# A change to a kernel

A Trainium2 kernel in Tile for eight cores. Each change is traced through the code before it is run; then its result is given, and at the end why.

## The inputs

From the reference program:

~~~python
D_MODEL = 1024
BATCH = 1
SEQ = 512
DEPTH = 1
NSA_WIDTH = D_MODEL // 2
POOL_WIDTH = D_MODEL // 4
SGU_WIDTH = D_MODEL // 4
MIX_WIDTH = NSA_WIDTH + POOL_WIDTH + SGU_WIDTH
NSA_HEADS = 8
NSA_KV_GROUPS = 2
HEADS_PER_GROUP = NSA_HEADS // NSA_KV_GROUPS
HEAD_DIM = NSA_WIDTH // NSA_HEADS
KV_WIDTH = NSA_KV_GROUPS * HEAD_DIM
GATE_WIDTH = NSA_HEADS * 3
CMP_STRIDE = 16
CMP_LEN = 2 * CMP_STRIDE
CMP_HIDDEN = 2 * HEAD_DIM
SEL_BLOCK = 64
SEL_TOPK = 16
N_LOCAL_SEL = 2
SEL_RATIO = SEL_BLOCK // CMP_STRIDE
SEL_AGG = (1.0, 2.0, 2.0, 2.0, 1.0)
FORCE_SCORE = 1e9
WINDOW = 512
Q_BLOCK = 128
REL_BUCKETS = 32
REL_MAX_DIST = 1024
POOL_WINDOWS = (2, 4, 8, 16)
POOL_GROUPS = len(POOL_WINDOWS)
POOL_CH = POOL_WIDTH // POOL_GROUPS
SGU_GROUPS = 4
SGU_CH = SGU_WIDTH // SGU_GROUPS
SGU_CHUNK = 128
IN_WIDTHS = (NSA_WIDTH, KV_WIDTH, KV_WIDTH, KV_WIDTH, KV_WIDTH, KV_WIDTH, KV_WIDTH,
             GATE_WIDTH, POOL_WIDTH, SGU_WIDTH, SGU_WIDTH)
MEM_LEN = 256
def setup_float32(seed: int = 0) -> dict:
    key = jax.random.key(0)
    ks = iter(jax.random.split(key, 40))
    def nrm(shape, scale):
        return jax.random.normal(next(ks), shape, F32) * scale
    def gain(shape):
        return 1.0 + 0.1 * jax.random.normal(next(ks), shape, F32)
    L, D, H2 = DEPTH, D_MODEL, 2 * FFN_HIDDEN
    return {
        'x': nrm((BATCH, SEQ, D), 1.0),
        'mem': nrm((BATCH, MEM_LEN, D), 1.0),
        'rel_bias': nrm((REL_BUCKETS, NSA_HEADS), 0.2),
        'mix_norm_pre': gain((L, D)),
        'mix_norm_post': gain((L, D)),
        'w_in': nrm((L, D, IN_WIDTH), D ** -0.5),
        'cmp_pos': nrm((L, 2, CMP_LEN, HEAD_DIM), 0.1),
        'cmp_w1': nrm((L, 2, CMP_LEN, HEAD_DIM, CMP_HIDDEN), (CMP_LEN * HEAD_DIM) ** -0.5),
        'cmp_b1': nrm((L, 2, CMP_HIDDEN), 0.01),
        'cmp_w2': nrm((L, 2, CMP_HIDDEN, HEAD_DIM), CMP_HIDDEN ** -0.5),
        'cmp_b2': nrm((L, 2, HEAD_DIM), 0.01),
        'pool_w': nrm((L, POOL_GROUPS, POOL_CH, POOL_CH), POOL_CH ** -0.5),
        'pool_scale': gain((L, POOL_WIDTH)),
        'sgu_norm_g': gain((L, SGU_WIDTH)),
        'sgu_norm_b': nrm((L, SGU_WIDTH), 0.01),
        'sgu_w': nrm((L, SGU_GROUPS, SGU_CHUNK, SGU_CHUNK), SGU_CHUNK ** -0.5),
        'sgu_b': gain((L, SGU_GROUPS, SGU_CHUNK)),
        'w_out': nrm((L, MIX_WIDTH, D), MIX_WIDTH ** -0.5),
        'mem_norm_pre': gain((L, D)),
        'mem_norm_kv': gain((L, D)),
        'mem_norm_post': gain((L, D)),
        'w_mq': nrm((L, D, D), D ** -0.5),
        'w_mk': nrm((L, D, D), D ** -0.5),
        'w_mv': nrm((L, D, D), D ** -0.5),
        'w_mo': nrm((L, D, D), D ** -0.5),
        'ffn_norm_pre': gain((L, D)),
        'ffn_norm_post': gain((L, D)),
        'w_up': nrm((L, D, H2), D ** -0.5),
        'conv_w': nrm((L, CONV_WIDTH, H2), CONV_WIDTH ** -0.5),
        'conv_b': nrm((L, H2), 0.01),
        'w_down': nrm((L, FFN_HIDDEN, D), FFN_HIDDEN ** -0.5),
    }
def setup_float32(seed=0):
    import zlib
    import numpy as np
    out = dict(_drawn_inputs(seed))
    spreads = {}
    factors = {'cmp_b1': 23.272, 'cmp_b2': 8.0, 'sgu_norm_b': 8.0, 'conv_b': 8.0}
    for name, (base, spread) in spreads.items():
        noise = np.random.default_rng([zlib.crc32(name.encode()), seed]).standard_normal(out[name].shape)
        drawn = base * np.exp(spread * noise) if base else spread * noise
        out[name] = __import__('jax').numpy.asarray(drawn.astype(out[name].dtype))
    for name, factor in factors.items():
        out[name] = (out[name] * factor).astype(out[name].dtype)
    return out
def setup_inputs():
    return {k: jnp.asarray(v).astype(jnp.bfloat16) for k, v in setup_float32(0).items()}
~~~

## The kernel

This version passes the check below. Parts that the changes do not touch are left out, as marked.

~~~python
import numpy as np
import ml_dtypes
from concourse import mybir
import concourse.bass as bass
F32 = mybir.dt.float32
BF = mybir.dt.bfloat16
AF = mybir.ActivationFunctionType
ALU = mybir.AluOpType
AX = mybir.AxisListType
GROUPS = [list(range(8))]
NEG = -1.0e30
EPS = 1e-6
WINS = (2, 4, 8, 16)
ORDER = (
    "pc S31 kvc S32 S21 R31 S22 R32 HK X31 sr R21 sx X32 dw R22 xw0 bx xw1 gw0 S11 g1 S12 X21 R11 Z1 V2 "
    "g2 g3 V0 vs2 g4 V1 vs0 gw1 kc vs1 V3 R12 kv vs3 Z1 sc S01 S02 cT ge X22 W0 R02 R01 cX ge1 C3 C2 X11 "
    "cC X12 Z2 T21 T31 X02 T30 X01 C1 T20 E30 W1 C0 E20 E21 E31 T10 gl T00 tc E00 P30 P20 pb P31 P21 P00 "
    "E10 pd bn ws tE dT P10 wT gz ln oP ms po mr xo oE vn pe md xT Z4 pm mp0 mS mp1 y0 mg1 mp2 mp3 mg2 y1 "
    "mg3 mg0 q1 u1 kk u2 n1 kA kq r1 vx ks "
).split()
def input_shard_spec():
    c = ("core_a", "core_b", "hbm")
    return {
        "rel_bias": (None, c),
        "w_mk": (None, None, c),
        "w_mv": (None, None, c),
    }
def _bf(a):
    return np.ascontiguousarray(a.astype(np.float32)).astype(ml_dtypes.bfloat16)
def _bucket(d):
    if d < 16:
        return d
    th = [16, 21, 27, 35, 46, 59, 77, 99, 128, 166, 216, 280, 363, 470]
    return 16 + sum(d >= t for t in th) - 1
# ... lines 35 to 70 left out
def kernel(tc, ins, outs):
# ... lines 72 to 78 left out
    scratch = nc.dram_tensor("revscr", [128, 640], BF)
    ET = mybir.EngineType
    est = contextlib.ExitStack()
    with tc.sbuf_pool(name="sb", bufs=1) as sb, \
            tc.tile_pool(name="ps", bufs=8, space=bass.MemoryType.PSUM) as psp, \
            tc.manual_schedule(engines={ET.PE, ET.Activation, ET.DVE, ET.SP, ET.Pool}):
        eb = est.enter_context(tc.sbuf_pool(name="eb", bufs=1))
        def bank(name):
            return psp.tile([128, 512], F32, tag="b", name=name)
        mm = nc.tensor.matmul
        act = nc.scalar.activation
        V = nc.vector
        G = nc.gpsimd
        paced = []
        def load(out, in_, depth=0):
            inst = nc.sync.dma_start(out=out, in_=in_)
            if depth and len(paced) >= depth:
                tc.add_manual_dep(inst.ins, paced[-depth].ins.name,
                                  mybir.DependencyInfo(mybir.DependencyClass.Sync, mybir.DependencyReason.DATA), reason="paced loads")
            if depth:
                paced.append(inst)
            return inst
# ... lines 101 to 106 left out
        ca = sb.tile([128, 128], BF, name="ca")
        ident = ca[:]
        cb = sb.tile([128, 384], BF, name="cb")
        pairs = cb[:, 0:128]
        esel = cb[0:4, 128:384]
        veca = sb.tile([8, 128], BF, name="veca")
        vec = sb.tile([128, 128], BF, name="vec")
        xt01 = eb.tile([128, 2, 1024], BF, tag="xs", name="xt01")
        xt = [xt01[:, i, :] for i in range(2)] + [eb.tile([128, 1024], BF, name=f"xt{i}") for i in range(2, 4)]
        wA = eb.tile([128, 8, 4, 64], BF, name="wA")
        wV = eb.tile([128, 8, 131], BF, name="wV")
        wQ = eb.tile([128, 8, 64], BF, name="wQ")
        w1 = eb.tile([128, 32, 128], BF, name="w1")
        rb0 = sb.tile([33, 1], BF, name="rb0")
        oh = eb.tile([33, 640], BF, name="oh")
        vm = sb.tile([128, 4], F32, name="vm")
        pos = sb.tile([32, 2, 64], BF, name="pos")
        w2 = sb.tile([128, 2, 64], BF, name="w2")
        b2v = sb.tile([1, 64], BF, name="b2v")
        xw = eb.tile([128, 1024], BF, name="xw")
        tab = eb.tile([128, 320], BF, name="tab")
        wP = eb.tile([128, 8, 768], BF, name="wP")
        mt = eb.tile([128, 2, 1024], BF, name="mt")
        wmk = eb.tile([128, 8, 128], BF, name="wmk")
        wmv = eb.tile([128, 8, 128], BF, name="wmv")
        wsl = eb.tile([64, 4, 128], BF, name="wsl")
        bs = sb.tile([4, 64], BF, name="bs")
        pw = sb.tile([128, 2, 64], BF, name="pw")
        sgb = eb.tile([128, 2, 256], BF, name="sgb")
        wos = sb.tile([128, 4, 1024], BF, name="wos")
        won = sb.tile([128, 4, 1024], BF, name="won")
        wmq = sb.tile([128, 8, 1024], BF, name="wmq", tag="wmq")
        wmo = sb.tile([128, 8, 1024], BF, name="wmo")
        cv = sb.tile([8, 352], BF, name="cv")
        gfin = sb.tile([128, 512], BF, name="gfin")
        mkall = sb.tile([128, 8, 256], BF, name="mkall")
        mvall = sb.tile([128, 8, 256], BF, name="mvall")
        oall = sb.tile([128, 8, 64], BF, name="oall")
        h3all = [sb.tile([128, 8, 4, 64], BF, name=f"h3all{h}") for h in range(2)]
        actall = [sb.tile([128 if j < 2 else 96, 8, 64], BF, name=f"actall{j}") for j in range(3)]
        fin = [sb.tile([128, 8, 256], BF, name=f"fin{j}") for j in range(2)]
# ... lines 148 to 154 left out
        def kvcols(j):
            return win[:, bass.ds(g * 64 + (512 + j * 128), 64)].rearrange("(k p) d -> p k d", p=128)
# ... lines 157 to 160 left out
        gkv = sb.tile([128, 8], BF, name="gkv")
# ... lines 162 to 169 left out
        def loads_b():
# ... lines 171 to 175 left out
            for h in range(2):
                for a in range(2):
                    load(w1[a * 64:(a + 1) * 64, h * 16:(h + 1) * 16, :], ins["cmp_w1"][0, a, h * 16:(h + 1) * 16].rearrange("l d h -> d l h"), 4)
            for n, j in enumerate([3, 5]):
                load(wV[:, :, n * 64:(n + 1) * 64], kvcols(j))
# ... lines 181 to 203 left out
        ones = sb.tile([128, 128], BF, name="ones")
        V.memset(ones[:], 1.0)
        warm = sb.tile([128, 512], BF, name="warm")
        V.memset(warm[:], 0.0)
        wb = bank("wb")
        def spin(n, cols=512, src=None):
            lw = warm[:, 0:128] if src is None else src
            for _ in range(n):
                mm(wb[:, 0:cols], lhsT=lw, rhs=warm[:, 0:cols], start=True, stop=True)
        epst = sb.tile([128, 2], F32, name="epst")
        V.memset(epst[:, 0:1], EPS)
        V.memset(epst[:, 1:2], -2.772588722239781)
        mhalf = sb.tile([128, 2], F32, name="mhalf")
        V.memset(mhalf[:], -0.5)
        rbx = eb.tile([33, 128], BF, name="rbx")
        V.memset(rbx[32:33, :], NEG)
        P0 = sb.tile([128, 4, 32], BF, name="P0")
        V.memset(P0[:], 0.0)
        def bc(v, n):
            return v.unsqueeze(2).to_broadcast([128, v.shape[1], n])
        ss = sb.tile([128, 8], F32, name="ss")
        lnt = sb.tile([128, 8], F32, name="lnt")
        rs = sb.tile([128, 8], F32, name="rs")
        gm = sb.tile([128, 8], F32, name="gm")
        def sumsq(src, i, on_act):
            junk = eb.tile([128, 1024], BF, tag=f"junk{int(on_act)}", name="junk")
            if on_act:
                act(junk[:], src, AF.Square, accum_out=ss[:, i:i + 1])
            else:
                V.tensor_tensor_reduce(junk[:], src, src, 1.0, 0.0, ALU.mult, ALU.add, ss[:, i:i + 1])
        def rstd(i, j):
            act(lnt[:, i:j], ss[:, i:j], AF.Ln, scale=1.0 / 1024, bias=epst[:, 0:1])
            act(rs[:, i:j], lnt[:, i:j], AF.Exp, scale=-0.5)
        def rdiag(i):
            dg = sb.tile([128, 128], BF, name=f"dg{i}")
            V.tensor_scalar(dg[:], ident, scalar1=rs[:, i:i + 1], scalar2=None, op0=ALU.mult)
            return dg
        spin(5)
# ... lines 242 to 249 left out
        rev = eb.tile([128, 640], BF, name="rev")
        act(rev[:, 0:512], r1[:], AF.Copy)
        act(rev[:, 512:640], r2[:, 0:128], AF.Copy)
        load(scratch[:, :], rev[:])
        load(wA[:, :, 2, :], kvcols(2))
        load(wA[:, :, 3, :], kvcols(4))
        T = sb.tile([128, 512], BF, name="T")
# ... lines 257 to 259 left out
        def fold(t, w):
            G.tensor_tensor(t, t, gm[:, 4:8].unsqueeze(2).to_broadcast([128, 4, w]), op=ALU.mult)
        sqq = sb.tile([128, 3, 64], F32, name="sqq")
        def sumsq_pool(src, i):
            sqp = eb.tile([128, 1024], F32, tag="xs", name="sqp")
            G.tensor_tensor(sqp[:], src, src, op=ALU.mult)
            for w in (512, 256, 128, 64):
                dst = sqq[:, i - 4, :] if w == 64 else sqp[:, 0:w]
                G.tensor_tensor(dst, sqp[:, 0:w], sqp[:, w:2 * w], op=ALU.add)
        fold(wA[:, 4:8, 2, :], 64)
        G.dma_start(out=cb[:], in_=d_ca[:, 128:512])
# ... lines 271 to 285 left out
        gx = eb.tile([128, 8, 512], BF, name="gx")
        pk = bank("pk")
        pq = bank("pq")
        def proj_kq(h):
            ts = slice(h * 256, (h + 1) * 256)
            for k in range(8):
                mm(pk[:, ts], lhsT=wA[:, k, 2:4, :].rearrange("p a d -> p (a d)"), rhs=gx[:, k, ts], start=(k == 0 and h == 0), stop=(k == 7), skip_group_check=True)
        def proj_q(h):
            ts = slice(h * 256, (h + 1) * 256)
            for k in range(8):
                for a in range(2):
                    mm(pq[a * 64:(a + 1) * 64, ts], lhsT=wQ[:, k, :], rhs=gx[:, k, ts], start=(k == 0 and h == 0), stop=(k == 7), skip_group_check=True)
        for i in range(4):
            ti = slice(i * 128, (i + 1) * 128)
            for h in range(2):
                xp = bank("xp")
                for k in range(4):
                    kk = h * 4 + k
                    mm(xp[:, k * 128:(k + 1) * 128], lhsT=xt[i][:, kk * 128:(kk + 1) * 128], rhs=ident, start=(k == 0), stop=(k == 3), skip_group_check=True)
                if h == 0:
                    V.tensor_tensor(gx[:, 0:4, ti], xp[:].rearrange("p (k t) -> p k t", k=4), bc(gm[:, 0:4], 128), op=ALU.mult)
                else:
                    act(gx[:, 4:8, ti], xp[:].rearrange("p (k t) -> p k t", k=4), AF.Copy)
            if i == 1:
                sumsq(xt[0][:], 0, True)
                sumsq(xt[1][:], 1, False)
        sumsq(xt[2][:], 2, False)
        junk3 = eb.tile([128, 512], BF, name="junk3")
        junk4 = eb.tile([128, 512], BF, name="junk4")
        V.tensor_tensor_reduce(junk3[:], xt[3][:, 0:512], xt[3][:, 0:512], 1.0, 0.0, ALU.mult, ALU.add, ss[:, 3:4])
        act(junk4[:], xt[3][:, 512:1024], AF.Square, accum_out=ss[:, 7:8])
        V.tensor_tensor(ss[:, 3:4], ss[:, 3:4], ss[:, 7:8], op=ALU.add)
        spin(3)
        proj_kq(0)
        proj_q(0)
        pvv = bank("pvv")
        mm(pvv[:, 0:64], lhsT=vec[0:64, :], rhs=ca[0:64, 0:64], start=True, stop=True)
        pp = bank("pp")
        mm(pp[:, 0:32], lhsT=pos[:].rearrange("l a d -> l (a d)"), rhs=ca[0:32, 0:32], start=True, stop=True)
        rstd(0, 4)
        dgs = [rdiag(i) for i in range(4)]
        vT = sb.tile([128, 64], F32, name="vT")
        G_POST, G_MEM, G_KV, G_MPOST, G_FFN = [vT[:, n * 8:(n + 1) * 8] for n in range(1, 6)]
        posT = sb.tile([128, 32], BF, name="posT")
        V.tensor_copy(vT[:], pvv[:, 0:64])
        V.tensor_copy(posT[:], pp[:, 0:32])
        gkvf = sb.tile([128, 8], F32, name="gkvf")
        V.tensor_copy(gkvf[:], gkv[:])
        G_KV = gkvf[:]
        proj_kq(1)
        rbp = bank("rbp")
        for i in range(4):
            mm(rbp[:, i * 128:(i + 1) * 128], lhsT=ones[:], rhs=dgs[i][:], start=(i == 0), stop=(i == 3))
        proj_q(1)
        rbc = eb.tile([128, 512], F32, name="rbc")
        act(rbc[:], rbp[:], AF.Copy)
        kT = sb.tile([128, 512], BF, name="kT")
        qT = sb.tile([128, 512], BF, name="qT")
        V.tensor_mul(kT[:], pk[:], rbc[:])
        V.scalar_tensor_tensor(qT[:], pq[:], 0.125, rbc[:], op0=ALU.mult, op1=ALU.mult)
        vsb = sb.tile([128, 4, 2, 2, 64], BF, name="vsb")
        gsb = sb.tile([128, 4, 3], F32, name="gsb")
        ge = sb.tile([128, 4, 3], F32, name="ge")
        ge1 = sb.tile([128, 4, 3], F32, name="ge1")
        mxs = sb.tile([128, 4, 3], F32, name="mxs")
        sms = sb.tile([128, 4, 3], F32, name="sms")
        cfs = sb.tile([128, 4, 3], F32, name="cfs")
        rcs = sb.tile([128, 4, 3], F32, name="rcs")
        kvc = eb.tile([128, 512], BF, name="kvc")
        b1 = sb.tile([128, 2], F32, name="b1")
        xh = sb.tile([128, 62], F32, name="xh")
        gt = sb.tile([128, 62], F32, name="gt")
        gh = sb.tile([128, 62], BF, name="gh")
        kcT = sb.tile([64, 31], BF, name="kcT")
        vc = sb.tile([31, 2, 64], BF, name="vc")
        sxc = sb.tile([128, 4, 32], F32, name="sxc")
        osb = sb.tile([128, 512], BF, name="osb")
        gw = eb.tile([128, 8, 128], BF, name="gw")
        psb = sb.tile([128, 256], BF, name="psb")
        vg = sb.tile([128, 256], BF, name="vg")
        ug = sb.tile([128, 128], BF, name="ug")
        bst = sb.tile([128, 6], F32, name="bst")
        bmv = sb.tile([128, 2], F32, name="bmv")
        lnv = sb.tile([128, 2], F32, name="lnv")
        mixT = sb.tile([128, 4, 64], BF, name="mixT")
        dT = sb.tile([128, 2, 64], BF, name="dT")
        wsT = sb.tile([128, 4, 64], BF, name="wsT")
        vn = [sb.tile([128, 256], BF, name=f"vn{e}") for e in range(3)]
        xT = sb.tile([128, 8, 64], BF, name="xT")
        xTg = sb.tile([128, 8, 64], BF, name="xTg")
        mg = eb.tile([128, 8, 256], BF, name="mg")
        kvs = [sb.tile([128, 256], BF, name=f"kvs{e}") for e in range(2)]
        B = {}
        D = {}
        U = {}
        def unit(name):
            def reg(fn):
                U[name] = fn
                return fn
            return reg
        def values(i):
            pv = B[f"pv{i}"] = bank("pv")
            for k in range(8):
                mm(pv[:, 0:131], lhsT=gx[:, k, i * 128:(i + 1) * 128], rhs=wV[:, k, :], start=(k == 0), stop=(k == 7))
        def values_out(i):
            pv = B[f"pv{i}"]
            act(vsb[:, i, :, :, :], pv[:, 0:128].rearrange("p (a d) -> p a d", a=2).unsqueeze(2).to_broadcast([128, 2, 2, 64]), AF.Copy, scale=rs[:, i:i + 1])
            act(gsb[:, i, :], pv[:, 128:131], AF.Copy, scale=rs[:, i:i + 1])
        def score(i, b):
            nk = 128 * (i + 1)
            s = slice((b - 1) * 64, b * 64)
            sp = B[f"sp{i}{b}"] = bank("sp")
            mm(sp[:, 0:nk], lhsT=qT[s, i * 128:(i + 1) * 128], rhs=kT[s, 0:nk], start=True, stop=True)
        def score_bias(i, b):
            nk = 128 * (i + 1)
            sx = D[f"sx{i}{b}"] = eb.tile([128, nk], F32, name=f"sx{i}{b}")
            V.tensor_tensor_reduce(sx[:], B[f"sp{i}{b}"][:, 0:nk], T[:, 384 - 128 * i:512], -1.0, 3.0e38, ALU.add, ALU.min, mxs[:, i, b:b + 1])
        def score_exp(i, b):
            nk = 128 * (i + 1)
            P = D[f"P{i}{b}"] = eb.tile([128, nk], BF, name=f"P{i}{b}")
            act(P[:], D[f"sx{i}{b}"][:], AF.Exp, scale=-1.0, bias=mxs[:, i, b:b + 1], accum_out=sms[:, i, b:b + 1])
        def coef(i):
            V.scalar_tensor_tensor(cfs[:, i, 1:3], sms[:, i, 1:3], 1.0, ge1[:, i, 1:3], op0=ALU.max, op1=ALU.mult)
            V.reciprocal(rcs[:, i, 1:3], cfs[:, i, 1:3])
            for b in (1, 2):
                dg = D[f"dg{i}{b}"] = eb.tile([128, 128], BF, name=f"adg{i}{b}")
                V.tensor_scalar(dg[:], ident, scalar1=rcs[:, i, b:b + 1], scalar2=None, op0=ALU.mult)
        def blocks(i, c):
            return [(b, j) for b in (1, 2) for j in range(i + 1)][c * 4:c * 4 + 4]
        def ptrans(i, c):
            ch = blocks(i, c)
            tp = B[f"tp{i}{c}"] = bank("tp")
            for n, (b, j) in enumerate(ch):
                mm(tp[:, n * 128:(n + 1) * 128], lhsT=D[f"P{i}{b}"][:, j * 128:(j + 1) * 128], rhs=D[f"dg{i}{b}"][:], start=(n == 0), stop=(n == len(ch) - 1), skip_group_check=True)
        def pevac(i, c):
            w = len(blocks(i, c)) * 128
            pt = D[f"pt{i}{c}"] = eb.tile([128, w], BF, name=f"pt{i}{c}")
            if c == 1 or i == 0:
                V.tensor_copy(pt[:], B[f"tp{i}{c}"][:, 0:w])
            else:
                act(pt[:], B[f"tp{i}{c}"][:, 0:w], AF.Copy)
        def pvmm(lhsT, rhs, i, last=False):
            st = "op" not in B
            if st:
                B["op"] = bank("op")
            mm(B["op"][:, i * 128:(i + 1) * 128], lhsT=lhsT, rhs=rhs, start=st, stop=last, skip_group_check=True)
        def pval(i, c):
            for n, (b, j) in enumerate(blocks(i, c)):
                pvmm(vsb[:, j, b - 1, :, :].rearrange("p a d -> p (a d)"), D[f"pt{i}{c}"][:, n * 128:(n + 1) * 128], i)
        for i in range(4):
            U[f"V{i}"] = lambda i=i: values(i)
            U[f"vs{i}"] = lambda i=i: values_out(i)
            U[f"C{i}"] = lambda i=i: coef(i)
            for b in (1, 2):
                U[f"S{i}{b}"] = lambda i=i, b=b: score(i, b)
                U[f"R{i}{b}"] = lambda i=i, b=b: score_bias(i, b)
                U[f"X{i}{b}"] = lambda i=i, b=b: score_exp(i, b)
            for c in range((2 * (i + 1) + 3) // 4):
                U[f"T{i}{c}"] = lambda i=i, c=c: ptrans(i, c)
                U[f"E{i}{c}"] = lambda i=i, c=c: pevac(i, c)
                U[f"P{i}{c}"] = lambda i=i, c=c: pval(i, c)
        U["ge"] = lambda: act(ge[:], gsb[:], AF.Exp, scale=-1.0)
        U["ge1"] = lambda: V.tensor_scalar(ge1[:], ge[:], scalar1=1.0, scalar2=None, op0=ALU.add)
        @unit("pc")
        def _():
            pc = B["pc"] = bank("pc")
            for k in range(8):
                mm(pc[:], lhsT=wA[:, k, 0:2, :].rearrange("p a d -> p (a d)"), rhs=gx[:, k, :], start=(k == 0), stop=(k == 7))
        U["kvc"] = lambda: V.tensor_mul(kvc[:], B["pc"][:], rbc[:])
        @unit("HK")
        def _():
            hh = B["hh"] = (bank("hk"), bank("hv"))
            for l in range(32):
                for a in range(2):
                    s = slice(a * 64, a * 64 + 64)
                    mm(hh[a][:, 0:31], lhsT=w1[s, l, :], rhs=kvc[s, l:l + 481:16], start=(l == 0), stop=False, skip_group_check=True)
                for a in range(2):
                    s = slice(a * 64, a * 64 + 64)
                    mm(hh[a][:, 31:32], lhsT=w1[s, l, :], rhs=posT[s, l:l + 1], start=False, stop=(l == 31), skip_group_check=True)
        @unit("bx")
        def _():
            hh = B["hh"]
            for a in range(2):
                V.tensor_add(b1[:, a:a + 1], hh[a][:, 31:32], vT[:, 50 + a:51 + a])
                V.tensor_scalar(xh[:, a * 31:(a + 1) * 31], hh[a][:, 0:31], scalar1=b1[:, a:a + 1], scalar2=None, op0=ALU.add)
        U["g1"] = lambda: act(gt[:], xh[:], AF.Square)
        @unit("g2")
        def _():
            V.tensor_scalar(gt[:], gt[:], scalar1=0.044715, scalar2=1.0, op0=ALU.mult, op1=ALU.add)
            V.tensor_tensor(gt[:], gt[:], xh[:], op=ALU.mult)
        U["g3"] = lambda: act(gt[:], gt[:], AF.Exp, scale=-1.5957691216057308)
        @unit("g4")
        def _():
            V.tensor_scalar(gt[:], gt[:], scalar1=1.0, scalar2=None, op0=ALU.add)
            V.reciprocal(gt[:], gt[:])
            V.tensor_tensor(gh[:], gt[:], xh[:], op=ALU.mult)
        @unit("kc")
        def _():
            pkc = B["pkc"] = bank("pkc")
            mm(pkc[0:64, 0:31], lhsT=w2[:, 0, :], rhs=gh[:, 0:31], start=True, stop=True)
            pvc = B["pvc"] = bank("pvc")
            mm(pvc[0:31, 0:64], lhsT=gh[:, 31:62], rhs=w2[:, 1, :], start=True, stop=False)
            mm(pvc[0:31, 0:64], lhsT=ones[0:1, 0:31], rhs=b2v[:], start=False, stop=True)
        @unit("kv")
        def _():
            act(kcT[:], B["pkc"][0:64, 0:31], AF.Identity, bias=vT[0:64, 52:53])
            act(vc[:], B["pvc"][0:31, 0:64].unsqueeze(1).to_broadcast([31, 2, 64]), AF.Copy)
        @unit("sc")
        def _():
            spc = B["spc"] = bank("spc")
            for i in range(4):
                mm(spc[:, i * 32:i * 32 + 31], lhsT=qT[0:64, i * 128:(i + 1) * 128], rhs=kcT[:], start=(i == 0), stop=(i == 3), skip_group_check=True)
        @unit("cT")
        def _():
            for i in range(4):
                nn = 8 * i + 7
                j0 = 384 - 128 * i + 31
                V.tensor_tensor_reduce(sxc[:, i, 0:nn], B["spc"][:, i * 32:i * 32 + nn], T[:, j0:j0 + 16 * (nn - 1) + 1:16], -1.0, 3.0e38, ALU.add, ALU.min, mxs[:, i, 0:1])
        @unit("cX")
        def _():
            for i in range(4):
                nn = 8 * i + 7
                act(P0[:, i, 0:nn], sxc[:, i, 0:nn], AF.Exp, scale=-1.0, bias=mxs[:, i, 0:1], accum_out=sms[:, i, 0:1])
        @unit("cC")
        def _():
            V.scalar_tensor_tensor(cfs[:, :, 0:1], sms[:, :, 0:1], 1.0, ge1[:, :, 0:1], op0=ALU.max, op1=ALU.mult)
            V.reciprocal(rcs[:, :, 0:1], cfs[:, :, 0:1])
            V.tensor_mul(rcs[:, 0, 0:1], rcs[:, 0, 0:1], vm[:, 0:1])
            for i in range(4):
                dg = D[f"cdg{i}"] = eb.tile([128, 128], BF, name=f"cdg{i}")
                V.tensor_scalar(dg[:], ident, scalar1=rcs[:, i, 0:1], scalar2=None, op0=ALU.mult)
        @unit("tc")
        def _():
            tpc = B["tpc"] = bank("tpc")
            for i in range(4):
                mm(tpc[0:31, i * 128:(i + 1) * 128], lhsT=P0[:, i, 0:31], rhs=D[f"cdg{i}"][:], start=(i == 0), stop=(i == 3), skip_group_check=True)
        @unit("tE")
        def _():
            ptc = D["ptc"] = eb.tile([31, 512], BF, name="ptc")
            act(ptc[:], B["tpc"][0:31, :], AF.Copy)
        @unit("oP")
        def _():
            for i in range(4):
                pvmm(vc[:].rearrange("p a d -> p (a d)"), D["ptc"][:, i * 128:(i + 1) * 128], i, last=True)
        U["sr"] = lambda: V.tensor_reduce(ss[:, 4:5], sqq[:, 0, :], axis=AX.X, op=ALU.add)
        U["ms"] = lambda: V.tensor_reduce(ss[:, 5:7], sqq[:, 1:3, :], axis=AX.X, op=ALU.add)
        @unit("sx")
        def _():
            rstd(4, 5)
        @unit("dw")
        def _():
            D["dgw"] = rdiag(4)
        def xwt(hf):
            xwp = B[f"xwp{hf}"] = bank("xwp")
            for k in range(4):
                mm(xwp[:, k * 128:(k + 1) * 128], lhsT=xw[:, (hf * 4 + k) * 128:(hf * 4 + k + 1) * 128], rhs=D["dgw"][:], start=(k == 0), stop=(k == 3))
        def gwt(hf):
            V.tensor_tensor(gw[:, hf * 4:(hf + 1) * 4, :], B[f"xwp{hf}"][:].rearrange("p (k t) -> p k t", k=4), bc(gm[:, hf * 4:(hf + 1) * 4], 128), op=ALU.mult)
        def wproj(k0, k1):
            if k0 == 0:
                B["pvw"] = bank("pvw")
                B["pu"] = bank("pu")
            pvw, pu = B["pvw"], B["pu"]
            for k in range(k0, k1):
                mm(pvw[:, 0:256], lhsT=gw[:, k, :], rhs=wP[:, k, 0:256], start=(k == 0), stop=False, skip_group_check=True)
                mm(pvw[:, 256:512], lhsT=gw[:, k, :], rhs=wP[:, k, 512:768], start=False, stop=(k == 7), skip_group_check=True)
                for m in range(2):
                    mm(pu[:, m * 64:(m + 1) * 64], lhsT=wP[:, k, 256 + m * 128:256 + (m + 1) * 128], rhs=gw[:, k, 64:128],
                       start=(k == 0 and m == 0), stop=(k == 7 and m == 1), skip_group_check=True)
        for h in range(2):
            U[f"xw{h}"] = lambda h=h: xwt(h)
            U[f"gw{h}"] = lambda h=h: gwt(h)
            U[f"W{h}"] = lambda h=h: wproj(h * 4, h * 4 + 4)
        @unit("gl")
        def _():
            nc.scalar.preload_act_table_set("gelu_apprx_tanh_and_others")
            act(vg[:], B["pvw"][:, 256:512], AF.Gelu_apprx_tanh)
            act(ug[:], B["pu"][:, 0:128], AF.Gelu_apprx_tanh)
        U["gz"] = lambda: nc.scalar.preload_act_table_set("natural_log_exp_and_others")
        U["pb"] = lambda: V.tensor_copy(psb[:], B["pvw"][:, 0:256])
        @unit("bn")
        def _():
            V.bn_stats(bst[:], vg[:])
            V.bn_aggr(bmv[:], bst[:])
        @unit("ln")
        def _():
            G.tensor_scalar(lnv[:, 0:1], bmv[:, 1:2], scalar1=EPS, scalar2=None, op0=ALU.add)
            G.tensor_tensor(lnv[:, 1:2], lnv[:, 0:1], mhalf[:, 0:1], op=ALU.pow)
        @unit("pd")
        def _():
            pd = B["pd"] = bank("pd")
            for gi in range(4):
                a = gi % 2
                mm(pd[a * 64:(a + 1) * 64, (gi // 2) * 64:(gi // 2 + 1) * 64], lhsT=psb[:, gi * 64:(gi + 1) * 64], rhs=tab[:, gi * 64:(gi + 1) * 64],
                   start=(gi < 2), stop=(gi >= 2), skip_group_check=True)
        U["dT"] = lambda: V.tensor_copy(dT[:].rearrange("p m t -> p (m t)"), B["pd"][:, 0:128])
        @unit("po")
        def _():
            po = B["po"] = [bank("po0"), bank("po1")]
            for gi in range(4):
                a, q = gi % 2, gi // 2
                s = slice(a * 64, a * 64 + 64)
                mm(po[a][s, q * 64:(q + 1) * 64], lhsT=pw[s, q, :], rhs=dT[s, q, :], start=(q == 0), stop=(q == 1), skip_group_check=True)
        @unit("pe")
        def _():
            for gi in range(4):
                a, q = gi % 2, gi // 2
                s = slice(a * 64, a * 64 + 64)
                act(mixT[s, q, :], B["po"][a][s, q * 64:(q + 1) * 64], AF.Copy, scale=vT[s, 48 + q:49 + q])
        @unit("ws")
        def _():
            pws = B["pws"] = bank("pws")
            for h in range(4):
                mm(pws[:, h * 64:(h + 1) * 64], lhsT=wsl[:, h, :], rhs=ca[0:64, 0:64], start=(h == 0), stop=(h == 3))
        U["wT"] = lambda: V.tensor_tensor(wsT[:], B["pws"][:, 0:256].rearrange("p (h t) -> p h t", h=4), tab[:, 256:320].unsqueeze(1).to_broadcast([128, 4, 64]), op=ALU.mult)
        @unit("vn")
        def _():
            V.tensor_scalar(vn[0][:], vg[:], scalar1=bmv[:, 0:1], scalar2=lnv[:, 1:2], op0=ALU.subtract, op1=ALU.mult)
            V.tensor_tensor(vn[1][:], vn[0][:], sgb[:, 0, :], op=ALU.mult)
            V.tensor_tensor(vn[2][:], vn[1][:], sgb[:, 1, :], op=ALU.add)
        @unit("pm")
        def _():
            pm = B["pm"] = bank("pm")
            for q in range(2):
                mm(pm[:, q * 64:(q + 1) * 64], lhsT=esel[:, q * 128:(q + 1) * 128], rhs=bs[:], start=(q == 0), stop=False, skip_group_check=True)
            for h in range(4):
                a, q = h % 2, h // 2
                mm(pm[a * 64:(a + 1) * 64, q * 64:(q + 1) * 64], lhsT=vn[2][:, h * 64:(h + 1) * 64], rhs=wsT[:, h, :], start=False, stop=True, skip_group_check=True)
        U["mS"] = lambda: V.tensor_tensor(mixT[:, 2:4, :].rearrange("p m t -> p (m t)"), B["pm"][:, 0:128], ug[:], op=ALU.mult)
        @unit("xo")
        def _():
            xop = B["xop"] = bank("xop")
            for k in range(8):
                mm(xop[:, k * 64:(k + 1) * 64], lhsT=xw[64:128, k * 128:(k + 1) * 128], rhs=ca[64:128, 64:128], start=(k == 0), stop=(k == 7))
        @unit("xT")
        def _():
            act(xT[:].rearrange("p k t -> p (k t)"), B["xop"][:], AF.Copy)
            G.tensor_tensor(xTg[:], xT[:], bc(G_MEM, 64), op=ALU.mult)
        @unit("mr")
        def _():
            G.tensor_scalar(lnt[:, 5:7], ss[:, 5:7], scalar1=1.0 / 1024, scalar2=EPS, op0=ALU.mult, op1=ALU.add)
            G.tensor_tensor(rs[:, 5:7], lnt[:, 5:7], mhalf[:], op=ALU.pow)
        @unit("md")
        def _():
            D["mdg"] = [rdiag(5), rdiag(6)]
        def mtrans(q):
            mp = B[f"mp{q}"] = bank("mp")
            for kk in range(2):
                for t in range(2):
                    k = q * 2 + kk
                    mm(mp[:, kk * 256 + t * 128:kk * 256 + (t + 1) * 128], lhsT=mt[:, t, k:1024:8], rhs=D["mdg"][t][:],
                       start=(kk == 0 and t == 0), stop=(kk == 1 and t == 1), skip_group_check=True)
        def mevac(q):
            mp = B[f"mp{q}"]
            if q % 2 == 0:
                V.tensor_tensor(mg[:, q * 2:(q + 1) * 2, :], mp[:].rearrange("p (k t) -> p k t", k=2), bc(G_KV[:, q * 2:(q + 1) * 2], 256), op=ALU.mult)
            else:
                for kk in range(2):
                    act(mg[:, q * 2 + kk, :], mp[:, kk * 256:(kk + 1) * 256], AF.Copy, scale=G_KV[:, q * 2 + kk:q * 2 + kk + 1])
        for q in range(4):
            U[f"mp{q}"] = lambda q=q: mtrans(q)
            U[f"mg{q}"] = lambda q=q: mevac(q)
        @unit("kk")
        def _():
            pkv = B["pkv"] = bank("pkv")
            for k in range(8):
                mm(pkv[:, 0:256], lhsT=wmk[:, k, :], rhs=mg[:, k, :], start=(k == 0), stop=(k == 7))
        @unit("kq")
        def _():
            pv = B["pmv"] = bank("pmv")
            for t in range(2):
                for k in range(8):
                    mm(pv[:, t * 128:(t + 1) * 128], lhsT=mg[:, k, t * 128:(t + 1) * 128], rhs=wmv[:, k, :], start=(t == 0 and k == 0), stop=(k == 7), skip_group_check=True)
        with tc.collective(replica_groups=GROUPS, shared_outs=[t[:] for t in rx], sems=10) as cc:
            sem = list(cc.sems)
            @unit("oE")
            def _():
                V.tensor_copy(osb[:], B["op"][:])
                cc.remote_dma_broadcast_einops(oall[:], osb[:], remote_sem=sem[1], rearrange="R p (S f) -> S p R f")
            @unit("ks")
            def _():
                act(kvs[1][:], B["pmv"][:, 0:256], AF.Copy)
                cc.remote_dma_broadcast_einops(mvall[:], kvs[1][:], remote_sem=sem[9], repeat="R p f -> S p R f")
            @unit("kA")
            def _():
                act(kvs[0][:], B["pkv"][:, 0:256], AF.Copy)
                cc.remote_dma_broadcast_einops(mkall[:], kvs[0][:], remote_sem=sem[0], repeat="R p f -> S p R f")
            @unit("y0")
            def _():
                yp = B["yp"] = bank("yp")
                for k in range(4):
                    for m in range(8):
                        mm(yp[:, m * 64:(m + 1) * 64], lhsT=wos[:, k, m * 128:(m + 1) * 128], rhs=mixT[:, k, :], start=(k == 0 and m == 0), stop=False, skip_group_check=True)
            @unit("y1")
            def _():
                cc.wait_inc(sem[1], 16, acquire=[oall[:]])
                omx = sb.tile([128, 4, 64], BF, name="omx")
                for a in range(2):
                    s = slice(a * 64, a * 64 + 64)
                    V.tensor_copy(omx[s, :, :], oall[s, a::2, :])
                for r in range(4):
                    for m in range(8):
                        mm(B["yp"][:, m * 64:(m + 1) * 64], lhsT=won[:, r, m * 128:(m + 1) * 128], rhs=omx[:, r, :], start=False, stop=(r == 3 and m == 7), skip_group_check=True)
            res1 = {}
            for nm in ("u1", "u2", "v1", "x1g"):
                res1[nm] = sb.tile([128, 8, 64], BF, name=nm)
            u1, u2, v1, x1g = [res1[nm] for nm in ("u1", "u2", "v1", "x1g")]
            sq1 = sb.tile([128, 512], BF, name="sq1")
            n1l = sb.tile([128, 64], F32, name="n1l")
            r1t = sb.tile([128, 64], BF, name="r1t")
            gpg = sb.tile([128, 8], F32, name="gpg")
            def yv():
                return B["yp"][:].rearrange("p (k t) -> p k t", k=8)
            U["q1"] = lambda: act(sq1[:], B["yp"][:], AF.Square)
            @unit("n1")
            def _():
                sp = B["n1"] = bank("n1")
                for m in range(8):
                    mm(sp[:, 0:64], lhsT=ones[:], rhs=sq1[:, m * 64:(m + 1) * 64], start=(m == 0), stop=(m == 7))
            @unit("r1")
            def _():
                act(n1l[:], B["n1"][:, 0:64], AF.Ln, scale=1.0 / 1024, bias=epst[:, 0:1])
                act(r1t[:], n1l[:], AF.Exp, scale=-0.5)
            U["u1"] = lambda: V.tensor_tensor(u1[:], yv(), bc(gpg[:], 64), op=ALU.mult)
            U["u2"] = lambda: V.tensor_tensor(u2[:], yv(), bc(G_POST, 64), op=ALU.mult)
            @unit("vx")
            def _():
                for h in range(2):
                    hs = slice(h * 4, h * 4 + 4)
                    V.tensor_tensor(v1[:, hs, :], u1[:, hs, :], r1t[:].unsqueeze(1).to_broadcast([128, 4, 64]), op=ALU.mult)
                    V.tensor_tensor(x1g[:, hs, :], v1[:, hs, :], xTg[:, hs, :], op=ALU.add)
            V.tensor_mul(gpg[:], G_POST, G_MEM)
            for name in ORDER:
# ... lines 719 to 723 left out
            late = est.enter_context(tc.tile_pool(name="late", bufs=1, reuse_waits="tile"))
            wup = late.tile([128, 8, 2, 352], BF, name="wup")
# ... lines 726 to 728 left out
            wd = [late.tile([128, 8, 1024], BF, name=f"wd{j}") for j in range(2)] + [sb.tile([96, 8, 1024], BF, name="wd2", tag="wmq")]
            def load_wd(j, r0, r1, after=None):
                n = 128 if j < 2 else 96
                src = ins["w_down"][0].rearrange("(r q) n -> q r n", q=352)
                for r in range(r0, r1):
                    inst = load(wd[j][:, r:r + 1, :], src[j * 128:j * 128 + n, r:r + 1, :], 4 if j < 2 else 5)
                    if after is not None and r == r0:
                        tc.add_manual_dep(inst.ins, after.ins.name,
                                          mybir.DependencyInfo(mybir.DependencyClass.Sync, mybir.DependencyReason.DATA), reason="behind the gather")
            load_wd(0, 0, 3)
            def fbc(r, n=8):
                return r.unsqueeze(1).to_broadcast([128, n, 64])
            def v3(t):
                return t.rearrange("p (k t) -> p k t", k=8)
            def res(name):
                return late.tile([128, 8, 64], BF, name=name)
            v2 = res("v2")
            V.tensor_tensor(v2[:], u2[:], fbc(r1t[:]), op=ALU.mult)
            x1 = res("x1")
            V.tensor_tensor(x1[:], v2[:], xT[:], op=ALU.add)
            gsq = sb.tile([128, 8], F32, name="gsq")
            V.tensor_mul(gsq[:], G_MPOST, G_MPOST)
            gfm = sb.tile([128, 8], F32, name="gfm")
            V.tensor_mul(gfm[:], G_MPOST, G_FFN)
            gq2 = late.tile([128, 8, 128], BF, name="gq2")
# ... lines 754 to 756 left out
            sq2 = late.tile([128, 512], BF, name="sq2")
# ... lines 758 to 760 left out
            def qproj(q, k0, k1):
                for k in range(k0, k1):
                    for m in range(4):
                        mm(qps[q][:, m * 64:(m + 1) * 64], lhsT=wmq[:, k, (q * 4 + m) * 128:(q * 4 + m + 1) * 128], rhs=x1g[:, k, :],
                           start=(k == 0 and m == 0), stop=(k == 7 and m == 3), skip_group_check=True)
            qm = [late.tile([128, 4, 64], BF, name=f"qm{q}") for q in range(2)]
            mxm = late.tile([128, 2], F32, name="mxm")
            nbm = late.tile([128, 2], F32, name="nbm")
            pmm = late.tile([128, 2, 256], BF, name="pmm")
            smm = late.tile([128, 2], F32, name="smm")
            rcm = late.tile([128, 2], F32, name="rcm")
            r2l = late.tile([128, 2], F32, name="r2l")
            sxx = late.tile([128, 64], F32, name="sxx")
            sps = []
            def mscores(q):
                sp2 = bank(f"sp2{q}")
                sps.append(sp2)
                for kk in range(2):
                    for a in range(2):
                        mm(sp2[a * 64:(a + 1) * 64, 0:256], lhsT=qm[q][:, a * 2 + kk, :], rhs=mkall[:, q * 4 + a * 2 + kk, :],
                           start=(kk == 0), stop=(kk == 1), skip_group_check=True)
            cc.wait_inc(sem[0], 16, acquire=[mkall[:]])
            cc.wait_inc(sem[9], 16, acquire=[mvall[:]])
# ... lines 784 to 788 left out
            for m in range(8):
                for a in range(2):
                    mm(r2p[a * 64:(a + 1) * 64, 0:1], lhsT=sq2[:, m * 64:(m + 1) * 64], rhs=ones[:, 0:1], start=(m == 0), stop=(m == 7), skip_group_check=True)
            qproj(1, 4, 8)
            V.tensor_reduce(mxm[:, 0:1], sps[0][:, 0:256], axis=AX.X, op=ALU.max, negate=True)
            act(r2l[:, 0:1], r2p[:, 0:1], AF.Ln, scale=1.0 / 1024, bias=epst[:, 0:1])
            act(r2l[:, 1:2], r2l[:, 0:1], AF.Exp, scale=-0.5, bias=epst[:, 1:2])
            act(qm[1][:].rearrange("p k t -> p (k t)"), qps[1][:, 0:256], AF.Copy)
            mscores(1)
            V.tensor_mul(nbm[:, 0:1], mxm[:, 0:1], r2l[:, 1:2])
# ... lines 799 to 806 left out
            pT = [late.tile([128, 2, 128], BF, name=f"pT{q}") for q in range(2)]
            for q in range(2):
                V.reciprocal(rcm[:, q:q + 1], smm[:, q:q + 1])
                dg = late.tile([128, 128], BF, name=f"mdgq{q}")
                V.tensor_scalar(dg[:], ident, scalar1=rcm[:, q:q + 1], scalar2=None, op0=ALU.mult)
                ptp = bank(f"ptp{q}")
                for t in range(2):
                    mm(ptp[:, t * 128:(t + 1) * 128], lhsT=pmm[:, q, t * 128:(t + 1) * 128], rhs=dg[:], start=(t == 0), stop=(t == 1), skip_group_check=True)
                if q == 0:
                    act(pT[q][:].rearrange("p a b -> p (a b)"), ptp[:, 0:256], AF.Copy)
                    spin(1)
                else:
                    V.tensor_copy(pT[q][:].rearrange("p a b -> p (a b)"), ptp[:, 0:256])
            om = [late.tile([128, 4, 64], BF, name=f"om{q}") for q in range(2)]
            for q in range(2):
                omp = bank(f"omp{q}")
                for a in range(2):
                    for d in range(2):
                        for t in range(2):
                            dt = q * 4 + a * 2 + d
                            c = a * 2 + d
                            mm(omp[:, c * 64:(c + 1) * 64], lhsT=mvall[:, dt, t * 128:(t + 1) * 128], rhs=pT[q][:, t, a * 64:(a + 1) * 64],
                               start=(c == 0 and t == 0), stop=(c == 3 and t == 1), skip_group_check=True)
                if q == 0:
                    act(om[q][:].rearrange("p k t -> p (k t)"), omp[:, 0:256], AF.Copy)
                else:
                    V.tensor_copy(om[q][:].rearrange("p k t -> p (k t)"), omp[:, 0:256])
# ... lines 834 to 836 left out
            for k in range(8):
                for m in range(8):
                    mm(y2[:, m * 64:(m + 1) * 64], lhsT=wmo[:, k, m * 128:(m + 1) * 128], rhs=om[k // 4][:, k % 4, :], start=(k == 0 and m == 0), stop=(k == 7 and m == 7), skip_group_check=True)
            sq3 = late.tile([128, 512], BF, name="sq3")
            act(sq3[:], y2[:], AF.Square)
# ... lines 842 to 845 left out
            r3l = late.tile([128, 64], F32, name="r3l")
            r3t = late.tile([128, 64], BF, name="r3t")
# ... lines 848 to 862 left out
            t4 = late.tile([128, 3, 64], F32, name="t4")
            V.tensor_tensor(t4[:, 0, :], suu[:, 0:64], r3t[:], op=ALU.mult)
            V.scalar_tensor_tensor(t4[:, 1, :], sxu[:, 0:64], 2.0, t4[:, 0, :], op0=ALU.mult, op1=ALU.add)
            V.tensor_tensor(t4[:, 2, :], t4[:, 1, :], r3t[:], op=ALU.mult)
            V.tensor_tensor(t4[:, 0, :], t4[:, 2, :], sxx[:], op=ALU.add)
            V.tensor_scalar(t4[:, 1, :], t4[:, 0, :], scalar1=0.0, scalar2=None, op0=ALU.max)
            r4l = late.tile([128, 64], F32, name="r4l")
            r4t = late.tile([128, 64], BF, name="r4t")
# ... lines 871 to 875 left out
            x2g = res("x2g")
            V.tensor_tensor(x2g[:], w3g[:], x1gf[:], op=ALU.add)
            h3 = [late.tile([128, 4, 64], BF, name=f"h3_{h}") for h in range(2)]
            for h in range(2):
# ... lines 880 to 886 left out
            x2 = res("x2")
            V.tensor_tensor(x2[:], w3[:], x1[:], op=ALU.add)
            spin(5, src=x2g[:, 0:2, :].rearrange("p k t -> p (k t)"))
            for h in range(2):
                cc.wait_inc(sem[2 + h], 16, acquire=[h3all[h][:]])
            xrp = bank("xrp")
            for k in range(8):
                a, j = k // 4, k % 4
                mm(xrp[a * 64:(a + 1) * 64, j * 128:(j + 1) * 128], lhsT=x2[:, k, :], rhs=ident, start=(j == 0), stop=(j == 3), skip_group_check=True)
            x2r = late.tile([128, 512], F32, name="x2r")
            act(x2r[:], xrp[:], AF.Copy)
            cvp = bank("cvp")
            for j in range(3):
                n = 128 if j < 2 else 96
                mm(cvp[0:n, j * 8:(j + 1) * 8], lhsT=cv[:, j * 128:j * 128 + n], rhs=ca[0:8, 0:8], start=(j == 0), stop=(j == 2), skip_group_check=True)
            cvT = sb.tile([128, 24], F32, name="cvT")
            V.tensor_copy(cvT[:, 0:16], cvp[:, 0:16])
# ... lines 904 to 917 left out
            def conv(j):
                n = 128 if j < 2 else 96
                rr = []
                gg = late.tile([128, 512], BF, tag="gg", name="gg", bufs=2)
                for half in range(2):
                    ap = aps[(j, half)]
                    w = [cvT[0:n, j * 8 + e:j * 8 + e + 1] for e in (half * 3, half * 3 + 1, half * 3 + 2, 6 + half)]
                    s0 = late.tile([128, 512], F32, tag=f"s0{half}", name="s0", bufs=2)
                    act(s0[0:n, :], ap[0:n, :], AF.Identity, scale=w[2], bias=w[3])
                    V.scalar_tensor_tensor(s0[0:n, 1:512], ap[0:n, 0:511], w[1], s0[0:n, 1:512], op0=ALU.mult, op1=ALU.add)
                    s1 = late.tile([128, 512], BF, tag=f"s1{half}", name="s1", bufs=2)
# ... lines 929 to 932 left out
                t = late.tile([n, 512], BF, name=f"act{j}")
                V.tensor_tensor(t[:], gg[0:n, :], rr[1][0:n, :], op=ALU.mult)
                cc.remote_dma_broadcast_einops(actall[j][:], t[:], remote_sem=sem[4 + j], rearrange="R p (S f) -> S p R f")
            def down(j):
                cc.wait_inc(sem[4 + j], 16, acquire=[actall[j][:]])
                for r in range(8):
                    for a in range(2):
                        mm(dp[a * 64:(a + 1) * 64, :], lhsT=actall[j][:, r, :], rhs=wd[j][:, r, a * 512:(a + 1) * 512],
                           start=(j == 0 and r == 0), stop=(j == 2 and r == 7), skip_group_check=True)
# ... lines 942 to 946 left out
            pairf = sb.tile([128, 128], F32, name="pairf")
            V.tensor_copy(pairf[:], pairs)
            ssd = sb.tile([128, 4], F32, name="ssd")
            uf = late.tile([128, 512], F32, name="uf")
            sqd = late.tile([128, 512], BF, tag="sq", name="sqd", bufs=2)
# ... lines 952 to 955 left out
            lf = sb.tile([128, 2], F32, name="lf")
            act(lf[:, 0:1], psm[:, 0:1], AF.Ln, scale=1.0 / 1024, bias=epst[:, 0:1])
            act(lf[:, 1:2], lf[:, 0:1], AF.Exp, scale=-0.5)
            for q in range(2):
                cs = slice(q * 256, (q + 1) * 256)
                x3 = sb.tile([128, 256], BF, name=f"x3{q}")
# ... lines 962 to 971 left out
~~~

## The check

Each version is built for the chip and then run in the instruction-level simulator with its race detector on. The run must end, and the outputs must be finite and agree with the reference within bounds. A version can fail by a data race, a semaphore race, a deadlock, NaN or inf, wrong values, a read of memory that it has not written, or a refusal by the build. The simulator fills memory that was never written with NaN and refuses most reads of bytes that still belong to an earlier tile. Tile gives a tile its slot at its first write; tiles of one tag take their slots in the order in which the code first writes them, while other ready work may be reordered; a deadlock over slots is found when the kernel is built.

## Change 1, to the kernel above

~~~diff
--- before.py
+++ after.py
@@ -326,9 +326,10 @@
         dgs = [rdiag(i) for i in range(4)]
         vT = sb.tile([128, 64], F32, name="vT")
         G_POST, G_MEM, G_KV, G_MPOST, G_FFN = [vT[:, n * 8:(n + 1) * 8] for n in range(1, 6)]
-        posT = sb.tile([128, 32], BF, name="posT")
+        kvc = eb.tile([128, 544], BF, name="kvc")
         V.tensor_copy(vT[:], pvv[:, 0:64])
-        V.tensor_copy(posT[:], pp[:, 0:32])
+        V.tensor_copy(kvc[:, 0:16], pp[:, 0:16])
+        V.tensor_copy(kvc[:, 528:544], pp[:, 16:32])
         gkvf = sb.tile([128, 8], F32, name="gkvf")
         V.tensor_copy(gkvf[:], gkv[:])
         G_KV = gkvf[:]
@@ -351,7 +352,6 @@
         sms = sb.tile([128, 4, 3], F32, name="sms")
         cfs = sb.tile([128, 4, 3], F32, name="cfs")
         rcs = sb.tile([128, 4, 3], F32, name="rcs")
-        kvc = eb.tile([128, 512], BF, name="kvc")
         b1 = sb.tile([128, 2], F32, name="b1")
         xh = sb.tile([128, 62], F32, name="xh")
         gt = sb.tile([128, 62], F32, name="gt")
@@ -451,23 +451,20 @@
             pc = B["pc"] = bank("pc")
             for k in range(8):
                 mm(pc[:], lhsT=wA[:, k, 0:2, :].rearrange("p a d -> p (a d)"), rhs=gx[:, k, :], start=(k == 0), stop=(k == 7))
-        U["kvc"] = lambda: V.tensor_mul(kvc[:], B["pc"][:], rbc[:])
+        U["kvc"] = lambda: V.tensor_mul(kvc[:, 16:528], B["pc"][:], rbc[:])
         @unit("HK")
         def _():
             hh = B["hh"] = (bank("hk"), bank("hv"))
-            for l in range(32):
-                for a in range(2):
-                    s = slice(a * 64, a * 64 + 64)
-                    mm(hh[a][:, 0:31], lhsT=w1[s, l, :], rhs=kvc[s, l:l + 481:16], start=(l == 0), stop=False, skip_group_check=True)
-                for a in range(2):
-                    s = slice(a * 64, a * 64 + 64)
-                    mm(hh[a][:, 31:32], lhsT=w1[s, l, :], rhs=posT[s, l:l + 1], start=False, stop=(l == 31), skip_group_check=True)
+            for l, a in [(l, a) for l in range(16) for a in range(2)] + [(l, a) for a in range(2) for l in range(16, 32)]:
+                s = slice(a * 64, a * 64 + 64)
+                c = l // 16
+                mm(hh[a][:, c:c + 32], lhsT=w1[s, l, :], rhs=kvc[s, l:l + 497:16], start=(l == 0), stop=(l == 31), skip_group_check=True)
         @unit("bx")
         def _():
             hh = B["hh"]
             for a in range(2):
-                V.tensor_add(b1[:, a:a + 1], hh[a][:, 31:32], vT[:, 50 + a:51 + a])
-                V.tensor_scalar(xh[:, a * 31:(a + 1) * 31], hh[a][:, 0:31], scalar1=b1[:, a:a + 1], scalar2=None, op0=ALU.add)
+                V.scalar_tensor_tensor(b1[:, a:a + 1], hh[a][:, 0:1], vT[:, 50 + a:51 + a], hh[a][:, 32:33], op0=ALU.add, op1=ALU.add)
+                V.tensor_scalar(xh[:, a * 31:(a + 1) * 31], hh[a][:, 1:32], scalar1=b1[:, a:a + 1], scalar2=None, op0=ALU.add)
         U["g1"] = lambda: act(gt[:], xh[:], AF.Square)
         @unit("g2")
         def _():
~~~

### Trace

1. Hunks in the diff's order.
 - Hunk 1: `posT`, a [128, 32] tile of `sb`, goes. `kvc` is now created here in `eb`, as [128, 544]. Two VectorE copies fill columns 0:16 and 528:544 from PSUM tile `pp`.
 - Hunk 2: the old [128, 512] `kvc` allocation goes.
 - Hunk 3, unit `kvc`: the product now lands in columns 16:528.
 - Hunk 3, unit `HK`: each (l, a) has one 32-column matmul instead of a 31-column and a 1-column one. The output is `hh[a][:, c:c + 32]` with `c = l // 16`, the moving operand is `kvc[s, l:l + 497:16]`, and the (l, a) order changes.
 - Hunk 3, unit `bx`: `b1` comes from one `scalar_tensor_tensor` over columns 0 and 32, and `xh` reads columns 1:32.

2. Space and names. `eb` gains 544·2 − 512·2 = 64 bytes per partition, and `sb` loses 32·2 = 64 bytes, so the growth is negligible. The only printed readers of `posT` were in `HK`, and they are gone. `kvc` is bound before the lambda and the units that use it run.

3. Does every byte of `kvc` get a writer before `HK` reads it? `V.tensor_copy(kvc[:, 0:16], pp[:, 0:16])` writes 0..15, `V.tensor_mul(kvc[:, 16:528], ...)` writes 16..527, and `V.tensor_copy(kvc[:, 528:544], pp[:, 16:32])` writes 528..543. The product has 512 columns, as do `pc` and `rbc`. ORDER puts `pc`, `kvc` and then `HK`, and Tile tracks the RAW dependencies on the tile. No byte is left unwritten.

4. What do the bytes mean? `pp[:, 0:32]` is the product of `pos` with a 32-column operand `ca[0:32, 0:32]`. The old code used its column l as the position for offset l. So `kvc[l]` is position l for l < 16, `kvc[16 + t]` is token t, and `kvc[512 + l]` is position l for l = 16..31.

5. Are the start flags sound over the new columns? For each a, the first matmul is l = 0 with `start=True`, writing columns 0..31. The Trainium skill's PSUM page says such a matmul clears the written bits of the whole 2 KiB bank over the quadrants it writes. Column 32 is first touched at l = 16 with start False; its bit is clear there, so it is overwritten rather than accumulated onto stale data. Column 0 gets l = 0..15 only, and columns 1..31 get all 32 offsets. Hence column 32 is not NaN.

6. Does the order raise a bank conflict between row tiles? a = 0 uses partitions 0..63 as rows and bank `hk`; a = 1 uses partitions 64..127 and bank `hv`. Each bank is written from one row tile only. For l ≥ 16 all of a = 0 comes first, then a = 1, and each ends with `stop` at l = 31. `bx` reads later on VectorE, and Tile adds its wait on the matmuls. This one closes on the two separate banks.

7. Bounds of the moving slice: `l:l + 497:16` gives indices l, l+16, ..., l+496, which is 32 elements. For l = 31 the last is 527 < 544, so it is in range. That count also shows that indices 528..543 are never reached by any trip. Why, then, were they written?

8. First half by hand. l = 0, c = 0: column m receives `kvc[16m]`. Column 0 gets position 0; column 1 gets `kvc[16]` = token 0; column 31 gets `kvc[496]` = token 480. The old code gave block n the token l + 16n; with block n in column n + 1, these agree. For l = 15, column 1 gets `kvc[31]` = token 15, and column 31 gets token 495. The first half is right.

9. Second half by hand. l = 16, c = 1: column 1 + m receives `kvc[16 + 16m]`. Column 1 (block 0) gets `kvc[16]` = token 0. The old `kvc[s, l:l + 481:16]` gave block 0 token 16 at l = 16. Middle trip l = 24: column 11 (block 10) has m = 10 and gets `kvc[184]` = token 168; the old code gave 24 + 160 = token 184. Last trip l = 31: column 31 (block 30) gets `kvc[511]` = token 495, where token 511 is needed. Every block's second half is 16 tokens too early.

10. Does the shift of the output by c compensate? Shifting the output right by one while the input start stays at l is what loses the 16 tokens: block n needs index 16 + 16n + l, and the code supplies 16n + l. No line adds 16·c to the slice.

11. Column 32. At l = 16 it gets `kvc[512]` = token 496, at l = 31 `kvc[527]` = token 511. It should hold the position term of offsets 16..31, in columns 528..543. So `b1` takes a projection of real token data in place of half the position bias, and that wrong bias is added to all 31 blocks through `V.tensor_scalar(xh...)`.

12. The new `bx` operand rules: `V.scalar_tensor_tensor(b1..., hh[a][:, 0:1], vT[:, 50 + a:51 + a], hh[a][:, 32:33], ...)` has in0 and in1 both in PSUM. The Trainium skill's PSUM page says a VectorE instruction may take at most one tensor input from PSUM, and that the second is read as zeros with no error on trn2. The scalar pointer `vT` does not count. So this is a second fault: the column 32 term may be dropped instead of added. No printed line shows that the builder refuses it. A refusal stays possible, yet the stated behaviour is a silent wrong value. Either way `b1` lacks the right position term.

13. Reading columns 1:32 into `xh` has 31 elements on both sides and matches step 8's placement. `b1` is written and then read on VectorE, with Tile placing the wait.

14. Size of the damage. `xh` feeds the gelu chain, `gh`, then `kcT` and `vc`, the whole compressed branch. Half of the contraction over 32 offsets uses the wrong tokens, and the bias error is common to all blocks, so averaging over the blocks by the softmax does not remove it. The branch goes through `oP` into `osb`, is broadcast, and enters `yp`. The tokens are rms-normalised projections of order one against positions of scale 0.1, so the error is not a rounding matter. Everything stays finite: the exponentials get ordinary arguments.

15. Weighing. Reads, slots, written bits and banks all hold. The wrong window in `HK` is met first and is certain on every schedule; the two-PSUM operand in `bx` adds either another wrong value or, less likely, a build refusal. The forecast is a finite result that departs from the reference.

Verdict before the run: it gives wrong values (chance of passing: 3 in 100).

### Result

The version was refused by the build.

~~~text
ValueError: I-592: both tensor inputs of this Vector instruction are in PSUM, and the engine takes the second as zeros. Copy one of them to SBUF first
I-592 was traced at kernel.py:530
~~~

## Trying a fix

Step 12 found the refused operand pair: I-592 at kernel.py:530 fits `scalar_tensor_tensor`, with `hh[a][:, 0:1]` and `hh[a][:, 32:33]` both in PSUM. Two adds through SBUF tile `b1` separate them. Steps 9 to 11 found the hidden window fault; `16 * c` supplies its missing shift.

~~~diff
--- before.py
+++ after.py
@@ -459,10 +459,11 @@
                 s = slice(a * 64, a * 64 + 64)
                 c = l // 16
-                mm(hh[a][:, c:c + 32], lhsT=w1[s, l, :], rhs=kvc[s, l:l + 497:16], start=(l == 0), stop=(l == 31), skip_group_check=True)
+                mm(hh[a][:, c:c + 32], lhsT=w1[s, l, :], rhs=kvc[s, l + 16 * c:l + 16 * c + 497:16], start=(l == 0), stop=(l == 31), skip_group_check=True)
         @unit("bx")
         def _():
             hh = B["hh"]
             for a in range(2):
-                V.scalar_tensor_tensor(b1[:, a:a + 1], hh[a][:, 0:1], vT[:, 50 + a:51 + a], hh[a][:, 32:33], op0=ALU.add, op1=ALU.add)
+                V.tensor_add(b1[:, a:a + 1], hh[a][:, 0:1], vT[:, 50 + a:51 + a])
+                V.tensor_add(b1[:, a:a + 1], hh[a][:, 32:33], b1[:, a:a + 1])
                 V.tensor_scalar(xh[:, a * 31:(a + 1) * 31], hh[a][:, 1:32], scalar1=b1[:, a:a + 1], scalar2=None, op0=ALU.add)
         U["g1"] = lambda: act(gt[:], xh[:], AF.Square)
~~~

Each add has one PSUM input. For l = 16..31, column n + 1 reads `kvc[16 + 16n + l]`, token 16n + l, and column 32 reads indices 528..543, the positions. The last slice stops at exactly 544. No tile or bank is added. The remaining risk is the mix of set and clear written bits in one matmul, which the per-element rule covers, so a pass is likely. Chance of passing: 92 in 100.

The patched version passed the check.

The pass confirms that the patched version builds and agrees with the reference; it was not run on a chip. The patch cures the fault, adds no order beyond the dependence through `b1`, and keeps the 32-column matmuls. It gives up the single-instruction sum. The two hunks were not tested apart, so the `16 * c` hunk rests on arithmetic. Copying one column to SBUF first would also serve.

## Why change 1 failed

A VectorE instruction takes at most one tensor input from PSUM; the rule is on the Trainium skill's PSUM page, and the build enforces it. Before the change, `tensor_add` took one PSUM column and `vT`, from SBUF.

The second fault has its own rule: here output column j must read `kvc[l + 16j]` at every l, so when the output start moves by c columns, the moving slice must move by c strides of 16. The old offset term wrote to columns that began at block 0, so it needed no such shift.

On a chip. The build refuses this version, so no program exists and nothing reaches a chip.

The trace in hindsight. Step 12 found the pair and its rule but took the chip's behaviour for the likely outcome: "the stated behaviour is a silent wrong value". Step 15 then called a refusal "less likely" and said that the wrong window "is met first". The verdict of wrong values was therefore false. The check lists a refusal by the build among the failures, and a build precedes any value, so the operand fault ranked first.

The numbers of steps 7 to 11 hold on a recount. The window fault did not show in the first run, since the build stopped. In the patched version the slice starts at `l + 16 * c`, so column 32 reads indices 528 to 543, and the last index is 31 + 16 + 496 = 543, inside 544 columns.

To carry over. When a Vector instruction is changed to combine two results of a matmul, check the memory of each tensor input (a pointer scalar does not count): two in PSUM are refused at build, and that refusal comes before any wrong value found elsewhere in the change.
